# S5 scan of the hybrid SSD/S5 kernel: coarser stages beside the projection matmuls, and output products gathered two groups to a PSUM bank

A Trainium2 kernel in Tile, reviewed for correctness before it was run.

## The reference

~~~python
import math
import jax, jax.numpy as jnp
from jax import lax
import numpy as np
D_MODEL = 1024
BATCH = 1
SEQ = 1024
DEPTH = 1
DEC_BATCH = 8
DEC_SEQ = 8
PAST_LEN = 8192
PAGE_SIZE = 128
SSD_EXPAND = 2
SSD_WIDTH = SSD_EXPAND * D_MODEL
SSD_HEAD_DIM = 64
SSD_HEADS = SSD_WIDTH // SSD_HEAD_DIM
SSD_GROUPS = 8
SSD_HEADS_PER_GROUP = SSD_HEADS // SSD_GROUPS
SSD_STATE = 128
SSD_CONV = 4
SSD_CHUNK = 128
SSD_CONV_DIM = SSD_WIDTH + 2 * SSD_GROUPS * SSD_STATE
S5_WIDTH = D_MODEL
S5_GROUP_SIZE = 16
S5_GROUPS = S5_WIDTH // S5_GROUP_SIZE
S5_STATE = 64
DT_MIN = 0.001
DT_MAX = 0.1
NORM_EPS = 1e-6
PROJ_SIZES = (SSD_WIDTH, SSD_CONV_DIM, SSD_HEADS, S5_WIDTH, S5_WIDTH, D_MODEL, D_MODEL)
PROJ_DIM = sum(PROJ_SIZES)
kernel_name = 'hybrid_ssd_s5_gated_decode_step'
def rmsnorm(x, w):
    xf = x.astype(jnp.float32)
    xf = xf * lax.rsqrt(jnp.mean(xf * xf, axis=-1, keepdims=True) + NORM_EPS)
    return (xf * w.astype(jnp.float32)).astype(x.dtype)
def causal_conv(xbc, conv_state, w, b):
    full = jnp.concatenate([conv_state.astype(xbc.dtype), xbc], axis=1)
    y = lax.conv_general_dilated(full, w.astype(xbc.dtype)[:, None, :], window_strides=(1,),
                                 padding='VALID', dimension_numbers=('NWC', 'WIO', 'NWC'),
                                 feature_group_count=xbc.shape[-1])
    return y + b.astype(xbc.dtype), full[:, -(SSD_CONV - 1):]
def ssd_chunked(x, dt, A, B, C, init_state):
    b, L = x.shape[0], x.shape[1]
    G, R, P, N = SSD_GROUPS, SSD_HEADS_PER_GROUP, SSD_HEAD_DIM, SSD_STATE
    Q = min(SSD_CHUNK, L)
    nc = -(-L // Q)
    pad = nc * Q - L
    X = x.astype(jnp.float32) * dt[..., None]
    dA = dt * A
    Bf = B.astype(jnp.float32)
    Cf = C.astype(jnp.float32)
    if pad:
        X = jnp.pad(X, ((0, 0), (0, pad), (0, 0), (0, 0)))
        dA = jnp.pad(dA, ((0, 0), (0, pad), (0, 0)))
        Bf = jnp.pad(Bf, ((0, 0), (0, pad), (0, 0), (0, 0)))
        Cf = jnp.pad(Cf, ((0, 0), (0, pad), (0, 0), (0, 0)))
    X = X.reshape(b, nc, Q, G, R, P)
    dA = dA.reshape(b, nc, Q, G, R).transpose(0, 3, 4, 1, 2)
    Bc = Bf.reshape(b, nc, Q, G, N)
    Cc = Cf.reshape(b, nc, Q, G, N)
    A_cs = jnp.cumsum(dA, axis=-1)
    causal = jnp.tril(jnp.ones((Q, Q), dtype=bool))
    Lmat = jnp.exp(jnp.where(causal, A_cs[..., :, None] - A_cs[..., None, :], -jnp.inf))
    CB = jnp.einsum('bclgn,bcsgn->bgcls', Cc, Bc)
    Y_diag = jnp.einsum('bgcls,bgrcls,bcsgrp->bclgrp', CB, Lmat, X)
    decay_states = jnp.exp(A_cs[..., -1:] - A_cs)
    states = jnp.einsum('bclgn,bgrcl,bclgrp->bcgrpn', Bc, decay_states, X)
    s0 = init_state.astype(jnp.float32).reshape(b, 1, G, R, P, N)
    states = jnp.concatenate([s0, states], axis=1)
    cz = jnp.cumsum(jnp.pad(A_cs[..., -1], ((0, 0), (0, 0), (0, 0), (1, 0))), axis=-1)
    causal_c = jnp.tril(jnp.ones((nc + 1, nc + 1), dtype=bool))
    decay_chunk = jnp.exp(jnp.where(causal_c, cz[..., :, None] - cz[..., None, :], -jnp.inf))
    new_states = jnp.einsum('bgrzc,bcgrpn->bzgrpn', decay_chunk, states)
    Y_off = jnp.einsum('bclgn,bcgrpn,bgrcl->bclgrp', Cc, new_states[:, :-1], jnp.exp(A_cs))
    Y = (Y_diag + Y_off).reshape(b, nc * Q, SSD_HEADS, P)[:, :L]
    return Y, new_states[:, -1].reshape(b, SSD_HEADS, P, N)
def s5_scan(u, lam_re, lam_im, log_dt, B_re, B_im, C_re, C_im, D, s0_re, s0_im):
    b, L = u.shape[0], u.shape[1]
    f32 = jnp.float32
    lam = lax.complex(lam_re.astype(f32), lam_im.astype(f32))
    step = jnp.exp(log_dt.astype(f32))[:, None]
    A_bar = jnp.exp(lam * step)
    B_bar = ((A_bar - 1.0) / lam)[..., None] * lax.complex(B_re.astype(f32), B_im.astype(f32))
    uf = u.astype(f32)
    Bu = jnp.einsum('gpk,blgk->blgp', B_bar, uf.reshape(b, L, S5_GROUPS, S5_GROUP_SIZE))
    s0 = lax.complex(s0_re.astype(f32), s0_im.astype(f32))
    Bu = Bu.at[:, 0].add(A_bar * s0)
    A_seq = jnp.broadcast_to(A_bar, Bu.shape)
    def combine(e1, e2):
        a1, b1 = e1
        a2, b2 = e2
        return a2 * a1, a2 * b1 + b2
    _, states = lax.associative_scan(combine, (A_seq, Bu), axis=1)
    Cmat = lax.complex(C_re.astype(f32), C_im.astype(f32))
    y = jnp.einsum('gkp,blgp->blgk', Cmat, states).real.reshape(b, L, S5_WIDTH) + D.astype(f32) * uf
    final = states[:, -1]
    return y.astype(u.dtype), final.real, final.imag
def hybrid_layer(x, conv0, ssm0, re0, im0, norm_w, w_in, conv_w, conv_b, dt_bias, A_log, D_ssd,
                 ssd_norm_w, w_down_ssd, lam_re, lam_im, log_dt, B_re, B_im, C_re, C_im, D_s5,
                 w_glu, b_glu, w_down_s5, w_out):
    b, L = x.shape[0], x.shape[1]
    h = rmsnorm(x, norm_w)
    proj = h @ w_in.astype(h.dtype)
    splits = [int(i) for i in np.cumsum(PROJ_SIZES)[:-1]]
    z_ssd, xbc, dt_raw, u5, z5, g_a, g_b = jnp.split(proj, splits, axis=-1)
    xbc, new_conv = causal_conv(xbc, conv0, conv_w, conv_b)
    xbc = jax.nn.silu(xbc)
    xs, Bs, Cs = jnp.split(xbc, [SSD_WIDTH, SSD_WIDTH + SSD_GROUPS * SSD_STATE], axis=-1)
    xs = xs.reshape(b, L, SSD_HEADS, SSD_HEAD_DIM)
    Bs = Bs.reshape(b, L, SSD_GROUPS, SSD_STATE)
    Cs = Cs.reshape(b, L, SSD_GROUPS, SSD_STATE)
    dt = jax.nn.softplus(dt_raw.astype(jnp.float32) + dt_bias.astype(jnp.float32))
    A = -jnp.exp(A_log.astype(jnp.float32))
    y_ssd, new_ssm = ssd_chunked(xs, dt, A, Bs, Cs, ssm0)
    y_ssd = y_ssd + D_ssd.astype(jnp.float32)[:, None] * xs.astype(jnp.float32)
    yz = (y_ssd.reshape(b, L, SSD_WIDTH) * jax.nn.silu(z_ssd.astype(jnp.float32)))
    yz = yz.reshape(b, L, SSD_GROUPS, SSD_WIDTH // SSD_GROUPS)
    yz = yz * lax.rsqrt(jnp.mean(yz * yz, axis=-1, keepdims=True) + NORM_EPS)
    yz = (yz.reshape(b, L, SSD_WIDTH) * ssd_norm_w.astype(jnp.float32)).astype(x.dtype)
    y_a = yz @ w_down_ssd.astype(x.dtype)
    y5, new_re, new_im = s5_scan(u5, lam_re, lam_im, log_dt, B_re, B_im, C_re, C_im, D_s5, re0, im0)
    y5 = jax.nn.gelu(y5)
    y5 = y5 * jax.nn.sigmoid(y5 @ w_glu.astype(y5.dtype) + b_glu.astype(y5.dtype))
    y5 = y5 * jax.nn.silu(z5)
    y_b = y5 @ w_down_s5.astype(x.dtype)
    mix = jax.nn.sigmoid(g_a) * y_a + jax.nn.sigmoid(g_b) * y_b
    out = x + mix @ w_out.astype(x.dtype)
    return out, new_conv, new_ssm, new_re, new_im
def setup_inputs(seed: int = 0) -> dict:
    key = jax.random.key(seed)
    ks = iter(jax.random.split(key, 40))
    f32 = jnp.float32
    def nrm(shape, scale):
        return jax.random.normal(next(ks), shape, f32) * scale
    def unif(shape, lo, hi):
        return jax.random.uniform(next(ks), shape, f32, lo, hi)
    dt0 = jnp.exp(unif((DEPTH, SSD_HEADS), math.log(DT_MIN), math.log(DT_MAX)))
    return {
        'x_prompt': nrm((BATCH, SEQ, D_MODEL), 1.0),
        'x_sample': nrm((DEC_BATCH, DEC_SEQ, D_MODEL), 1.0),
        'state_conv': nrm((DEPTH, DEC_BATCH, SSD_CONV - 1, SSD_CONV_DIM), 1.0),
        'state_ssm': nrm((DEPTH, DEC_BATCH, SSD_HEADS, SSD_HEAD_DIM, SSD_STATE), 0.5),
        'state_s5_re': nrm((DEPTH, DEC_BATCH, S5_GROUPS, S5_STATE), 0.3),
        'state_s5_im': nrm((DEPTH, DEC_BATCH, S5_GROUPS, S5_STATE), 0.3),
        'norm_w': 1.0 + nrm((DEPTH, D_MODEL), 0.02),
        'w_in': nrm((DEPTH, D_MODEL, PROJ_DIM), D_MODEL ** -0.5),
        'conv_w': nrm((DEPTH, SSD_CONV, SSD_CONV_DIM), SSD_CONV ** -0.5),
        'conv_b': nrm((DEPTH, SSD_CONV_DIM), 0.02),
        'dt_bias': dt0 + jnp.log(-jnp.expm1(-dt0)),
        'A_log': jnp.log(unif((DEPTH, SSD_HEADS), 1.0, 16.0)),
        'D_ssd': 1.0 + nrm((DEPTH, SSD_HEADS), 0.02),
        'ssd_norm_w': 1.0 + nrm((DEPTH, SSD_WIDTH), 0.02),
        'w_down_ssd': nrm((DEPTH, SSD_WIDTH, D_MODEL), SSD_WIDTH ** -0.5),
        'lam_re': -0.5 + nrm((DEPTH, S5_GROUPS, S5_STATE), 0.01),
        'lam_im': math.pi * jnp.arange(S5_STATE, dtype=f32) + nrm((DEPTH, S5_GROUPS, S5_STATE), 0.01),
        'log_dt': unif((DEPTH, S5_GROUPS), math.log(DT_MIN), math.log(DT_MAX)),
        'B_re': nrm((DEPTH, S5_GROUPS, S5_STATE, S5_GROUP_SIZE), (2 * S5_GROUP_SIZE) ** -0.5),
        'B_im': nrm((DEPTH, S5_GROUPS, S5_STATE, S5_GROUP_SIZE), (2 * S5_GROUP_SIZE) ** -0.5),
        'C_re': nrm((DEPTH, S5_GROUPS, S5_GROUP_SIZE, S5_STATE), S5_STATE ** -0.5),
        'C_im': nrm((DEPTH, S5_GROUPS, S5_GROUP_SIZE, S5_STATE), S5_STATE ** -0.5),
        'D_s5': nrm((DEPTH, S5_WIDTH), 1.0),
        'w_glu': nrm((DEPTH, S5_WIDTH, S5_WIDTH), S5_WIDTH ** -0.5),
        'b_glu': nrm((DEPTH, S5_WIDTH), 0.02),
        'w_down_s5': nrm((DEPTH, S5_WIDTH, D_MODEL), S5_WIDTH ** -0.5),
        'w_out': nrm((DEPTH, D_MODEL, D_MODEL), D_MODEL ** -0.5),
        'final_norm_w': 1.0 + nrm((D_MODEL,), 0.02),
    }
def reference(x_prompt, x_sample, state_conv, state_ssm, state_s5_re, state_s5_im, norm_w, w_in,
              conv_w, conv_b, dt_bias, A_log, D_ssd, ssd_norm_w, w_down_ssd, lam_re, lam_im, log_dt,
              B_re, B_im, C_re, C_im, D_s5, w_glu, b_glu, w_down_s5, w_out, final_norm_w):
    def run(x, conv0, ssm0, re0, im0):
        convs, ssms, res, ims = [], [], [], []
        for l in range(DEPTH):
            x, c, s, r, i = hybrid_layer(
                x, conv0[l], ssm0[l], re0[l], im0[l], norm_w[l], w_in[l], conv_w[l], conv_b[l],
                dt_bias[l], A_log[l], D_ssd[l], ssd_norm_w[l], w_down_ssd[l], lam_re[l], lam_im[l],
                log_dt[l], B_re[l], B_im[l], C_re[l], C_im[l], D_s5[l], w_glu[l], b_glu[l],
                w_down_s5[l], w_out[l])
            convs.append(c)
            ssms.append(s)
            res.append(r)
            ims.append(i)
        return (rmsnorm(x, final_norm_w), jnp.stack(convs), jnp.stack(ssms),
                jnp.stack(res), jnp.stack(ims))
    bp = x_prompt.shape[0]
    zc = jnp.zeros((DEPTH, bp, SSD_CONV - 1, SSD_CONV_DIM), x_prompt.dtype)
    zs = jnp.zeros((DEPTH, bp, SSD_HEADS, SSD_HEAD_DIM, SSD_STATE), jnp.float32)
    z5 = jnp.zeros((DEPTH, bp, S5_GROUPS, S5_STATE), jnp.float32)
    y_prompt, conv_p, ssm_p, re_p, im_p = run(x_prompt, zc, zs, z5, z5)
    y_sample, conv_s, ssm_s, re_s, im_s = run(x_sample, state_conv, state_ssm, state_s5_re, state_s5_im)
    return (y_prompt, y_sample, conv_p, ssm_p, re_p, im_p, conv_s, ssm_s, re_s, im_s)
_first_inputs = setup_inputs
def setup_inputs(seed=0):
    import zlib
    import numpy as np
    out = dict(_first_inputs(seed))
    spreads = {}
    factors = {}
    for name, (base, spread) in spreads.items():
        noise = np.random.default_rng([zlib.crc32(name.encode()), seed]).standard_normal(out[name].shape)
        drawn = base * np.exp(spread * noise) if base else spread * noise
        out[name] = __import__('jax').numpy.asarray(drawn.astype(out[name].dtype))
    for name, factor in factors.items():
        out[name] = (out[name] * factor).astype(out[name].dtype)
    return out
_narrow_inputs = setup_inputs
def setup_inputs(seed=0):
    out = dict(_narrow_inputs(seed))
    wider = {'D_ssd': 12.0, 'ssd_norm_w': 6.32, 'lam_re': 4.77, 'b_glu': 12.0, 'final_norm_w': 3.5}
    for name, times in wider.items():
        mean = out[name].mean()
        out[name] = (mean + times * (out[name] - mean)).astype(out[name].dtype)
    return out
_drawn_inputs = setup_inputs
def setup_inputs(seed=0):
    import zlib
    import numpy as np
    out = dict(_drawn_inputs(seed))
    spreads = {}
    factors = {'b_glu': 4.568}
    for name, (base, spread) in spreads.items():
        noise = np.random.default_rng([zlib.crc32(name.encode()), seed]).standard_normal(out[name].shape)
        drawn = base * np.exp(spread * noise) if base else spread * noise
        out[name] = __import__('jax').numpy.asarray(drawn.astype(out[name].dtype))
    for name, factor in factors.items():
        out[name] = (out[name] * factor).astype(out[name].dtype)
    return out
~~~

## The kernel before

This version passed the check below.

Parts that the change does not touch are left out, as marked.

~~~python
import math
from contextlib import ExitStack
from itertools import chain
import numpy as np
import concourse.bacc as bacc
import concourse.bass as bass
import concourse.tile as tile
from concourse import mybir
from concourse.bass_utils import run_bass_kernel_spmd
F32 = mybir.dt.float32
F32R = mybir.dt.float32r
I32 = mybir.dt.int32
AF = mybir.ActivationFunctionType
ALU = mybir.AluOpType
MUL, ADD, SUB, MAX, MIN = ALU.mult, ALU.add, ALU.subtract, ALU.max, ALU.min
P = 128
TOK = 1088
BLOCKS = ((0, 512), (512, 288), (800, 288))
HALF, QTR = 544, 272
RAW, SQ = 4, 7
RATE_S5 = 1.57
BEFORE = (0, 0, 0, 0, 0, 0, 1, 1, 1, 1, 1, 1, 1, 1, 1, 1, 1, 1)
BESIDE = (2, 1, 1, 1, 2, 1, 1, 2, 1, 1, 3, 1, 2, 1, 1, 0, 2, 1)
AFTER = (2, 1, 2, 2, 1, 2, 2, 1, 2, 2, 1, 2, 3, 0, 0)
WARM = 8
EPS = 1e-6
NOSYNC = mybir.DependencyInfo(mybir.DependencyClass.NoSync, mybir.DependencyReason.DATA)
NEG = -1e30
STORES = {2: ((0, 2), (2, 4), (4, 6), (6, 8)), 5: ((0, 1), (5, 6), (1, 3), (6, 7), (3, 5), (7, 8))}
W_GLU, W_DS5, W_DSSD, W_OUT = 80, 88, 96, 112
C_ID, C_TRI, C_NEG, C_STRI, C_SNEG, C_SBLK, C_EYE, C_ONE, C_R4, C_S3, C_S4 = 0, 128, 256, 384, 448, 512, 576, 592, 720, 724, 728
NCONST = 760
K_NW, K_CW, K_CB, K_SNW, K_BG, K_DS, K_D5, K_DTB, K_AL, K_FW = 0, 8, 136, 168, 184, 192, 208, 216, 248, 280
NPACK = 288
class Ordered:
    def __init__(self, tc, engine):
        self.tc, self.engine, self.last, self.filler = tc, engine, None, None
        self.every, self.count = 1, 0
    def __getattr__(self, name):
        f = getattr(self.engine, name)
        def call(*args, **kw):
            ins = f(*args, **kw).ins
            if self.last is not None:
                self.tc.add_manual_dep(ins, self.last.name, NOSYNC, reason="order")
            self.last = ins
            self.count += 1
            if self.filler and self.count % self.every == 0:
                filler, self.filler = self.filler, None
                next(filler, None)
                self.filler = filler
        return call
class Kernel:
    def __init__(self, ctx, tc, a):
        self.ctx, self.tc, self.a, self.nc = ctx, tc, a, tc.nc
        self.n = 0
        self.pe = Ordered(tc, tc.nc.tensor)
        self.sync0 = Ordered(tc, tc.nc.sync)
        self.side = []
        self.credit = 0.0
        self.sums = self.s0 = None
    def pool(self, name, side=None, **kw):
        p = self.tc.tile_pool(name=name, bufs=1, side=side, reuse_waits="tile", **kw)
        return p
    def name(self, s):
        self.n += 1
        return f"{s}_{self.n}"
    def t(self, pool, shape, tag, bufs=1, dt=F32):
        return pool.tile(shape, dt, tag=tag, bufs=bufs, name=self.name(tag))
# ... lines 69 to 72 left out
    def psum(self, tag):
        bufs = {"d": 3, "t": 2, "y": 2, "s": 1}[tag]
        return self.pp.tile([P, 512], F32, tag=tag, bufs=bufs, name=self.name("ps" + tag))
# ... lines 76 to 91 left out
    def rsqrt(self, pool, v, shape, tag, V=None):
        for y in self.rsqrt_steps(pool, v, shape, tag, V or self.nc.vector):
            pass
        return y
    def weights(self, idx, sync=None, S=None, V=None, cut=0):
# ... lines 97 to 106 left out
    def split(w, S, V):
        hi, lo, raw = w
        S.copy(hi, raw)
        V.tensor_tensor(lo, raw, hi.bitcast(F32), op=SUB)
    def dense(self, idx, xh, xl, evac, blocks=BLOCKS, w=None, mid=None):
        wh, wl, _ = w or self.weights(idx)
        n = 8
        for bi, (b0, nb) in enumerate(blocks):
            ps = self.psum("d")
            for k in range(n):
                if mid and k == 4:
# ... lines 118 to 123 left out
    def drive(self, main, rate=0.0):
        for part in main:
            self.credit += next(rate, 1) if hasattr(rate, "__next__") else rate * (part or 1)
            while self.credit >= 1:
                self.credit -= 1
                self.stage()
    def stage(self):
        while self.side:
            try:
                next(self.side[0])
                return True
            except StopIteration:
                self.side.pop(0)
        return False
    def flush(self):
        while self.stage():
            pass
        self.credit = 0.0
    def cmul_steps(self, E, tmp, shape, ore, oim, ar, ai, br, bi, tag="cm"):
# ... lines 143 to 151 left out
    def cmul(self, *args, **kw):
        for _ in self.cmul_steps(*args, **kw):
            pass
    def setup(self):
        nc, ctx = self.nc, self.ctx
        self.cp = ctx.enter_context(self.pool("const", side="left"))
        self.wp = ctx.enter_context(self.pool("weights", side="left"))
        self.sg = ctx.enter_context(self.pool("stage", side="left"))
        self.pp = ctx.enter_context(self.pool("psum", space=bass.MemoryType.PSUM))
        self.dp = ctx.enter_context(self.tc.tile_pool(name="dram", bufs=1, space=bass.MemoryType.DRAM))
        self.cn = self.t(self.cp, [P, NCONST], "cn")
# ... lines 163 to 169 left out
        for nm, sh in (("cs", [32, TOK]), ("yz", [16, P, TOK]), ("ssq", [8, TOK]), ("rs", [8, TOK]),
                       ("dt", [P, TOK]), ("sz5", [8, P, TOK]), ("ta", [8, P, TOK]), ("tb", [8, P, TOK]), ("mb", [8, P, TOK])):
            self.d[nm] = [self.dp.tile(sh[1:], F32, tag=f"{nm}{i}", name=f"d_{nm}{i}") for i in range(sh[0])] \
                if len(sh) == 3 else self.dp.tile(sh, F32, tag=nm, name=f"d_{nm}")
    def zt(self):
        return self.t(self.sg, [P, 512], "zt", 3)
    def norm_in(self, tiles, dst, V, params):
        nc, a, pk = self.nc, self.a, self.pk
        S, G = Ordered(self.tc, nc.scalar), Ordered(self.tc, nc.gpsimd)
# ... lines 179 to 182 left out
        W = HALF // 4
# ... lines 184 to 186 left out
        def weight(j, cuts=(0, 8)):
            ws[j] = [self.t(self.wp, [P, 8, P], tag, 2, dt) for tag, dt in (("whi", F32R), ("wlo", F32R), ("raw", F32))]
            for k in zip(cuts, cuts[1:]):
                sync.dma_start(ws[j][2][:, slice(*k)], a["wt"][tiles[j]][:, slice(*k)])
                yield
        def weight_split(j, k0, k1):
            wh, wl, wr = (x[:, k0:k1] for x in ws[j])
            S.copy(wh, wr)
            V.tensor_tensor(wl, wr, wh.bitcast(F32), op=SUB)
        def product(j, h, k):
            wh, wl, _ = ws[j]
            for b in range(2):
                if k == 0:
                    bank[j, h, b] = self.psum("tdyddtyd"[4 * h + 2 * (j % 2) + b])
                for i, (l, m) in enumerate(((wh, self.hh), (wl, self.hh), (wh, self.hl))):
                    self.mm(bank[j, h, b][:, :QTR], l[:, k], m[k][:, part(h, b)], start=k + i == 0, stop=k == 7 and i == 2)
        def pair(j, h, lag):
            for k in range(8 + lag):
# ... lines 205 to 208 left out
                for jj, kk in ((j, k), (j + 1, k - lag)):
                    if kk == 7:
                        for b in range(2):
                            ps = bank[jj, h, b][:, :QTR]
                            if jj < RAW:
                                raw[jj, h, b] = self.t(p0, [P, QTR], "z", 12)
                                if jj < 2:
                                    S.copy(raw[jj, h, b], ps)
                                else:
                                    V.tensor_tensor(raw[jj, h, b], ps, rsb[:, part(h, b)], op=MUL)
# ... lines 219 to 221 left out
        def some(g, n):
            for _ in range(n):
                next(g, None)
        with ExitStack() as st:
            p0 = st.enter_context(self.pool("p0", side="left"))
# ... lines 227 to 229 left out
            S.activation(on, wu[:, :32], AF.Copy, bias=1.0)
            acc = [self.psum("s"), None]
            for _ in range(WARM):
                self.mm(acc[0][:, :P], wu, wu, start=True, stop=True)
            xr, sq, half = {}, {}, {}
            rsb = self.t(p0, [P, TOK], "rsb")
# ... lines 236 to 245 left out
            def add(h, ks):
                acc[h] = acc[h] or self.psum("s")
                for k in ks:
                    for j in range(4):
                        self.mm(acc[h][32 * j:32 * j + 32, :W], on, sq[h, k][:, W * j:W * j + W], start=k == 0, stop=k == 7)
            def norms(h):
                v = self.t(p0, [P, W], "v")
                V.tensor_scalar(v, acc[h][:, :W], 1.0 / 1024, EPS, op0=MUL, op1=ADD)
                rs = self.rsqrt(p0, v, [P, W], "r", V)
                half[h] = self.t(p0, [P, 4, W], "sq", SQ)
                V.tensor_tensor(half[h], rs.unsqueeze(1).to_broadcast([P, 4, W]),
                                self.cn[:, C_R4:C_R4 + 4].unsqueeze(2).to_broadcast([P, 4, W]), op=MUL)
            def spread(h, b):
                ps = self.psum("s")
                self.mm(ps[:, :QTR], self.ones, half[h][:, 2 * b:2 * b + 2].rearrange("p j w -> p (j w)"), start=True, stop=True)
                S.copy(rsb[:, part(h, b)], ps[:, :QTR])
            def steps(h, b, tag):
                ps = self.psum(tag)[:, :QTR]
                for k in range(8):
                    j = k % 4
# ... lines 266 to 298 left out
            load(0, 0)
            next(w0)
            load(0, 1)
            next(w0)
            for k in range(2, 8):
                if k == 3:
# ... lines 305 to 318 left out
            for k in range(2, 8):
                if k == 4:
                    S.copy(ws[1][0], ws[1][2])
                split_hi(k, 0)
                split_lo(k, 0)
# ... lines 324 to 333 left out
            A = pair(0, 0, 4)
# ... lines 335 to 341 left out
            some(weight(3), 1)
            next(params)
            gt = gates(0, (0, 1))
            A = pair(0, 1, 4)
# ... lines 346 to 369 left out
            A = pair(2, 0, 4)
# ... lines 371 to 382 left out
            A = pair(2, 1, 4)
# ... lines 384 to 403 left out
        for h in range(2):
            yield from pair(4, h, 4)
    def decays(self, p):
        nc, pk, cn = self.nc, self.pk, self.cn
        V, S = nc.vector, nc.scalar
        W = 288
# ... lines 410 to 415 left out
        yield
        ps = self.psum("t")
        for c in range(9):
            n = P if c < 8 else 64
            self.mm(ps[:n, c * 32:(c + 1) * 32], dts[:, c * P:c * P + n], self.cn[:, C_S4:C_S4 + 32], start=True, stop=True)
        dt = self.dt
        bc = lambda c0: pk[:, c0:c0 + 32].unsqueeze(1).to_broadcast([P, 9, 32])
# ... lines 423 to 488 left out
    def conv_tile(self, p, idx, mt, out):
        nc = self.nc
        V, S, G = nc.vector, nc.scalar, nc.gpsimd
# ... lines 492 to 495 left out
        def evac(bi, b0, nb, ps):
            if bi < 2:
                S.copy(xp[:, 3 + b0:3 + b0 + nb], ps)
            else:
# ... lines 500 to 505 left out
                W = 1112
# ... lines 507 to 528 left out
    def silu_out(self, idx, dst, cut=0):
        w = self.weights(idx, cut=cut)
        yield from self.dense(idx, self.hh, self.hl, lambda bi, b0, nb, ps: self.silu_evac(dst, b0, ps), w=w)
    def tanh_out(self, idx, dst):
        nc = self.nc
        def evac(bi, b0, nb, ps):
            th = self.zt()
            nc.scalar.activation(th[:, :nb], ps, AF.Tanh, scale=0.5)
            nc.sync.dma_start(dst[:, b0:b0 + nb], th[:, :nb])
        yield from self.dense(idx, self.hh, self.hl, evac)
    def ssd(self, p, g, xcs, szs):
        nc, a = self.nc, self.a
        V, S, G = nc.vector, nc.scalar, nc.gpsimd
# ... lines 542 to 551 left out
        def prepare(c):
            smp = c == 8
            L = 64 if smp else P
# ... lines 555 to 565 left out
            else:
                xs = [s[:, cl] for s in (x0, x1, Bc, Cc)]
            pt = self.psum("t")
            for j in range(3):
                self.tr(pt[:L, j * P:(j + 1) * P], xs[j], self.ident)
            self.mm(pt[:L, 384:384 + L], xs[2], xs[3], start=True, stop=True)
            m = self.t(p, [P, 4, L], "msk", 2)
            ng = self.cn[:64, C_SNEG:C_SNEG + 64] if smp else self.neg
# ... lines 574 to 577 left out
            if not smp:
                S.copy(bt, pt[:, 256:384])
            xdt = self.t(p, [P, 256], "xdt", 2)
            V.tensor_tensor(h4(xdt[:L]), h4(pt[:L, :256]), self.dt[:L, hc:hc + 4].unsqueeze(2).to_broadcast([L, 4, 64]), op=MUL)
# ... lines 582 to 589 left out
        def stack(h, bs, xd):
            own, other, last = (slice(32 * q, 32 * q + 32) for q in (h, 1 - h, 2))
            b3, x3 = self.t(p, [P, P], "b3", 2, F32R)[:96], self.t(p, [P, 256], "x3", 2, F32R)[:96]
            S.copy(b3[own], bs[own])
            S.copy(b3[last], bs[own])
            V.tensor_tensor(b3[other], bs[own], b3[own].bitcast(F32), op=SUB)
            S.copy(x3[own], xd[own])
            S.copy(x3[other], xd[own])
            V.tensor_tensor(x3[last], xd[own], x3[own].bitcast(F32), op=SUB)
            bx = self.t(p, [96, 4, P], "bx", 2, F32R)
# ... lines 600 to 602 left out
        def earlier():
            C = chunk[8][3][3]
            ps = self.psum("s")
            for b in range(8):
                self.mm(ps[32 * (b % 4):32 * (b % 4) + 32, 256 * (b // 4):256 * (b // 4) + 256],
                        C[:, 32 * (b // 4):32 * (b // 4) + 32], s0[:, b], start=True, stop=True)
            past = self.t(p, [P, 2, 4, 64], "bca", 2)
            V.tensor_tensor(past, ps.rearrange("p (b h q) -> p b h q", b=2, h=4),
# ... lines 611 to 614 left out
            return past
        def outputs(c, past=None):
            L, hc, cl, xs, ea, m, bt, xdt, xd, bx = chunk[c]
            smp = c == 8
            for q in range(2):
                yp = self.psum("y")
                two = [(2 * q + hh, yp[64 * hh:64 * hh + 64, :L]) for hh in range(2)]
                hs = lambda h: slice(64 * h, 64 * h + 64)
                for h, o in two:
                    self.mm(o, xdt[:L, hs(h)], m[:L, h], start=True, stop=c == 0)
                if smp:
                    for b in range(2):
                        for h, o in two:
                            self.mm(o[:, 32 * b:32 * b + 32], past[:, b, h],
                                    self.cn[:, :160].rearrange("p (j c) -> p j c", c=40)[:, :, :8], start=False, stop=b == 1)
                elif c > 0:
                    for h, o in two:
                        self.mm(o, state[0][:, hs(h)], ea[:, h], start=False, stop=True)
                V.scalar_tensor_tensor(ys[q][:, cl], xs[q], self.pk[:, K_DS + 2 * g + q:K_DS + 2 * g + q + 1], yp[:, :L], op0=MUL, op1=ADD)
            if not smp:
                sp = self.psum("s")
                self.mm(sp[:, :256], bt, xd, start=True, stop=True)
                new = self.t(p, [P, 256], "st", 2)
                if c == 0:
# ... lines 639 to 646 left out
        def round_(r):
            bx, x3 = chunk[8][-1][r]
            for tag, b in ((("s", 0), ("t", 2)), (("y", 0), ("y", 2)))[r]:
                sp = self.psum(tag)
                for j in range(2):
                    self.mm(sp[:, 256 * j:256 * j + 256], bx[:, b + j], x3, start=True, stop=True)
                sv = s0[:, 4 * r + b:4 * r + b + 2].rearrange("p b q -> p (b q)")
                V.tensor_tensor(sv, sv, sp, op=ADD)
# ... lines 655 to 658 left out
        if self.sums:
            self.sums()
            yield
        outputs(8, past)
        yield
        for r in range(2):
# ... lines 665 to 670 left out
        for c in range(8):
            if c < 7:
                prepare(c + 1)
                yield
            outputs(c)
            yield
        for q in range(2):
# ... lines 678 to 683 left out
        def sums():
            ps = self.psum("s")
            for j in range(4):
                for q in range(n):
                    self.mm(ps[32 * j:32 * j + 32, :272], self.ones[:, :32], xcs[q][:, 272 * j:272 * j + 272], start=q == 0, stop=q == n - 1)
            r = self.zt()[:, :272]
            S.copy(r, ps[:, :272])
            for j in range(4):
                nc.sync.dma_start(self.d["ssq"][g:g + 1, 272 * j:272 * j + 272], r[32 * j:32 * j + 1])
        self.sums = sums
    def s5_params(self, p, px, V):
        nc, a = self.nc, self.a
        G = nc.gpsimd
# ... lines 697 to 741 left out
        yield
        step, _ = yield from exp(x, 32, "ex1", False)
        ar = tm("ar")
        V.tensor_tensor(ar[:, :32], lr, step, op=MUL)
# ... lines 746 to 750 left out
        yield
        mag, magm1 = yield from exp(ar, 64, "ex2", True)
        two_pi = 2 * np.pi
        c1 = 6.28125
        c2 = float(np.float32(np.floor((two_pi - c1) * 2 ** 22) / 2 ** 22))
        c3 = float(np.float32(two_pi - c1 - c2))
        def reduce(x):
# ... lines 758 to 762 left out
            for c in (c1, c2, c3):
                V.scalar_tensor_tensor(x, n, -c, x, op0=MUL, op1=ADD)
                yield
        yield from reduce(ang[:, :32])
        V.tensor_scalar(ang[:, 32:], ang[:, :32], 8.0, None, op0=MUL)
        yield
        yield from reduce(ang[:, 32:])
        h, h2, sn, cs = tm("h"), tm("h2"), tm("sn"), tm("cs")
        V.tensor_scalar(h, ang, 0.5, None, op0=MUL)
# ... lines 772 to 819 left out
        cf = tm("cf")
        yield from self.cmul_steps(V, px, [P, 32], cf[:, :32], cf[:, 32:], m_re, a_im[:, :32], il[:, :32], il[:, 32:])
        b3 = lambda x, n=16: x.unsqueeze(2).to_broadcast([P, 32, n])
        self.bb = self.t(p, [P, 2, 32, 16], "bb")
        yield from self.cmul_steps(V, px, [P, 32, 16], self.bb[:, 0], self.bb[:, 1], b3(cf[:, :32]), b3(cf[:, 32:]), bp[:, 0], bp[:, 1])
        ap = self.ap = self.t(p, [P, 2, 32, 9], "ap")
        V.memset(ap[:, 0, :, 0], 1.0)
# ... lines 827 to 834 left out
        for lo, n in ((1, 1), (2, 2), (4, 3)):
            yield from self.cmul_steps(V, px, [P, 32, n], ap[:, 0, :, lo + 1:lo + 1 + n], ap[:, 1, :, lo + 1:lo + 1 + n],
                      ap[:, 0, :, 1:1 + n], ap[:, 1, :, 1:1 + n], b3(ap[:, 0, :, lo], n), b3(ap[:, 1, :, lo], n))
        self.apr = self.t(p, [P, 2, 32, 8], "apr")
# ... lines 839 to 850 left out
        for n in (1, 2, 4, 8):
            yield from self.cmul_steps(V, px, [P, 32, n], e1[:, 0, :, n:2 * n], e1[:, 1, :, n:2 * n], e1[:, 0, :, :n], e1[:, 1, :, :n],
                      b3(e1[:, 0, :, n - 1], n), b3(e1[:, 1, :, n - 1], n))
        V.memset(e16[:, 0, :, 0], 1.0)
# ... lines 855 to 859 left out
        for lo, hi, n, o in ((1, 1, 1, 2), (1, 2, 1, 3), (2, 2, 1, 4), (1, 4, 3, 5)):
            yield from self.cmul_steps(V, px, [P, 32, n], e16[:, 0, :, o:o + n], e16[:, 1, :, o:o + n], e16[:, 0, :, lo:lo + n], e16[:, 1, :, lo:lo + n],
                      b3(e16[:, 0, :, hi], n), b3(e16[:, 1, :, hi], n))
        self.fin = self.t(p, [P, 2, 32, 9], "fin")
    def u_tile(self, p, i):
        nc = self.nc
        S = nc.scalar
        ub = self.t(p, [P, 8, 136], "ub", 1)
        def evac(bi, b0, nb, ps):
            npr = min(nb, 1024 - b0)
            S.copy(ub[:, :, 8 + b0 // 8:8 + (b0 + npr) // 8], ps[:, :npr].rearrange("p (c j) -> p j c", j=8))
            if npr < nb:
                S.copy(ub[:, :, 0:8], ps[:, npr:].rearrange("p (c j) -> p j c", j=8))
                nc.sync.dma_start(self.ud[i].rearrange("(j k) g c -> (k g) j c", j=8), ub)
        yield from self.dense(48 + i, self.hh, self.hl, evac)
    def s5(self, p):
        nc, a = self.nc, self.a
        V, S, G = nc.vector, nc.scalar, nc.gpsimd
        B = [dict() for _ in range(9)]
        def kernels(i):
# ... lines 880 to 882 left out
            gd = self.dp.tile([P, 240], F32, tag=f"gd{i}", name=f"d_gd{i}")
# ... lines 884 to 886 left out
            CA = self.t(p, [P, 2, 4, 9, 16], "CA", 3)
# ... lines 888 to 895 left out
            V.scalar_tensor_tensor(f(CA[:, 1]), f(t1), -1.0, f(t2), op0=MUL, op1=SUB)
            b["CA"] = CAf = CA.rearrange("p r q t k -> p r q (t k)")
            bd = self.t(p, [P, 2, 4, 32], "bd")
            G.memset(bd, 0.0)
            G.tensor_copy(bd[:64, :, :, 0:16], bb[:64])
            G.tensor_copy(bd[64:, :, :, 16:32], bb[64:])
            Bs = b["Bs"] = self.t(p, [P, 2, 4, 8, 16], "Bs")
            B4 = lambda x: x.unsqueeze(2).to_broadcast([P, 4, 8, 16])
            self.cmul(V, p, [P, 4, 8, 16], Bs[:, 0], Bs[:, 1], A4(apr[:, 0], 8), A4(apr[:, 1], 8), B4(bb[:, 0]), B4(bb[:, 1]))
            yield
            kp = self.psum("t")
            for q in range(4):
                for r in range(2):
                    self.mm(kp[32 * q:32 * q + 32, :P], bd[:, r, q], CAf[:, r, q, :P], start=r == 0, stop=r == 1)
            gb = self.t(p, [P, 240], "gb")
            G.memset(gb[:, :112], 0.0)
            V.scalar_tensor_tensor(gb[:, 112:128], self.cn[:, C_EYE:C_EYE + 16], self.pk[:, K_D5 + i:K_D5 + i + 1], kp[:, :16], op0=MUL, op1=ADD)
            V.tensor_copy(gb[:, 128:], kp[:, 16:P])
            nc.sync.dma_start(gd, gb)
            bT = b["bT"] = self.t(p, [P, 2, 4, P], "bT")
            for r in range(2):
                ps = self.psum(("t", "s")[r])
                for q in range(4):
                    self.tr(ps[:, q * P:(q + 1) * P], Bs[:, r, q].rearrange("p j k -> p (j k)"), self.ident)
                S.copy(bT[:, r].rearrange("p q m -> p (q m)"), ps)
            yield
            Tp = b["Tp"] = self.t(p, [P, 8, P], "Tp", 2)
            for j in range(8):
                nc.sync.dma_start(Tp[16 * j:16 * j + 16], gd.rearrange("(g k) c -> k g c", g=8)[:, :, 112 - 16 * j:240 - 16 * j])
        def inputs(i):
            b = B[i]
            ps4 = slice(4 * i, 4 * i + 4)
            U = b["U"] = self.t(p, [P, 8, 136], "U", 2)
            nc.sync.dma_start(U, self.ud[i])
            tb = self.t(p, [P, 2, 4, 8, 16], "tb")
            X4 = lambda x: x.unsqueeze(3).to_broadcast([P, 4, 8, 16])
            Y4 = lambda x: x.unsqueeze(2).to_broadcast([P, 4, 8, 16])
            self.cmul(V, p, [P, 4, 8, 16], tb[:, 0], tb[:, 1], X4(self.e16[:, 0, ps4]), X4(self.e16[:, 1, ps4]),
                      Y4(self.e1[:, 0, ps4]), Y4(self.e1[:, 1, ps4]))
            tv = tb.rearrange("p r q a b -> p r q (a b)")
            yield
            bs = self.t(p, [P, 2, 4, 136], "bs")
            for q2 in range(2):
                for r in range(2):
                    ps = self.psum("yt"[q2])
                    for qq in range(2):
                        q = 2 * q2 + qq
                        for e in range(2):
                            self.mm(ps[64 * e:64 * e + 64, 136 * qq:136 * qq + 136], b["bT"][:, r, q, 64 * e:64 * e + 64],
                                    U[:, 2 * q + e], start=True, stop=True)
                    S.copy(bs[:, r, 2 * q2:2 * q2 + 2].rearrange("p q c -> p (q c)"), ps[:, :272])
                yield
            br = self.t(p, [P, 2, 4, P], "br")
            bpr = bs[:, :, :, 8:]
            for o, x, y, op in ((0, 0, 1, ADD), (1, 1, 0, SUB)):
                t1, t2 = self.t(p, [P, 4, P], "ca1"), self.t(p, [P, 4, P], "ca2")
                V.tensor_tensor(t1, bpr[:, x], tv[:, 0], op=MUL)
                V.tensor_tensor(t2, bpr[:, y], tv[:, 1], op=MUL)
                V.tensor_tensor(br[:, o], t1, t2, op=op)
            sc = self.t(p, [P, 2, 4, P], "sc")
            for q in range(4):
                r8 = self.r8[:, 4 * i + q:4 * i + q + 1].to_broadcast([P, P])
                for r in range(2):
                    V.tensor_tensor_scan(sc[:, r, q], r8, br[:, r, q], 0.0, op0=MUL, op1=ADD)
            Sb = b["Sb"] = self.t(p, [P, 2, 4, 137], "Sb", 2)
            for r in range(2):
                G.tensor_copy(Sb[:, r, :, 0:8], self.st0[:, r, ps4])
                G.memset(Sb[:, r, :, 8:9], 0.0)
            so = Sb[:, :, :, 9:]
            self.cmul(V, p, [P, 4, P], so[:, 0], so[:, 1], sc[:, 0], sc[:, 1], tv[:, 0], tv[:, 1], tag="ca")
            G.tensor_copy(self.fin[:, :, ps4, 8], Sb[:, :, :, 136])
            a8 = lambda r: self.ap[:, r, ps4, 8].unsqueeze(2).to_broadcast([P, 4, 8])
            s0 = self.st0[:, :, ps4]
            fs = self.t(p, [P, 2, 4, 8], "fs")
            self.cmul(G, p, [P, 4, 8], fs[:, 0], fs[:, 1], a8(0), a8(1), s0[:, 0], s0[:, 1], tag="cf")
            for r in range(2):
                G.tensor_tensor(self.fin[:, r, ps4, 0:8], fs[:, r], bs[:, r, :, 0:8], op=ADD)
        def outputs(i):
            b = B[i]
            yb = self.t(p, [P, 8, 136], "yb")
            CAf, Tp, U, Sb = b["CA"], b["Tp"], b["U"], b["Sb"]
            for q in range(4):
                ps = [self.psum("yt"[q % 2]) for _ in range(2)]
                for e in range(2):
                    self.mm(ps[e][:, :136], Tp[:, 2 * q + e], U[:, 2 * q + e], start=True, stop=False)
                for r in range(2):
                    for e in range(2):
                        rs = slice(64 * e, 64 * e + 64)
                        self.mm(ps[e][:, :136], CAf[rs, r, q, 16:], Sb[rs, r, q, :136], start=False, stop=r == 1)
                for e in range(2):
                    S.copy(yb[:, 2 * q + e], ps[e][:, :136])
                yield
            nc.sync.dma_start(self.yd[i], yb)
        def run(g, n=99):
            for _, _ in zip(range(n), g):
                yield
        ker = [kernels(i) for i in range(8)]
        next(ker[0])
        yield
        yield from run(ker[0])
        for i in range(9):
            if i < 8:
                inp = inputs(i)
                next(inp)
                if i < 7:
                    next(ker[i + 1])
                yield
                yield from run(inp, 2)
                for _ in inp:
                    pass
                yield
            if i:
                yield from outputs(i - 1)
            if i < 7:
                yield from run(ker[i + 1])
        nc.sync.dma_start(a["s5o"], self.fin)
    def gelu_tile(self, p, i):
        nc = self.nc
        V, S = nc.vector, nc.scalar
        yl = self.t(p, [P, 8, 136], "yl", 2)
        nc.sync.dma_start(yl, self.yd[i].rearrange("(i k) g c -> (k g) i c", i=8))
        yg = self.t(p, [P, TOK], "yg", 2)
        S.activation(yg[:, :1024].rearrange("p (c j) -> p j c", j=8), yl[:, :, 8:], AF.Gelu_apprx_tanh)
        S.activation(yg[:, 1024:].rearrange("p (c j) -> p j c", j=8), yl[:, :, :8], AF.Gelu_apprx_tanh)
        S.copy(self.yh[i], yg)
        V.tensor_tensor(self.yl[i], yg, self.yh[i].bitcast(F32), op=SUB)
    def glu(self, p, gh, gl):
        nc, pk = self.nc, self.pk
        V, S, G = nc.vector, nc.scalar, nc.gpsimd
        bh = self.t(p, [P, 8], "bh")
        V.tensor_scalar(bh, pk[:, K_BG:K_BG + 8], 0.5, None, op0=MUL)
        for m in range(8):
            sz = self.t(p, [P, TOK], "sz", 2)
            nc.sync.dma_start(sz, self.d["sz5"][m])
            y = self.t(p, [P, TOK], "y", 1)
            G.tensor_tensor(y, self.yh[m].bitcast(F32), self.yl[m].bitcast(F32), op=ADD)
            G.tensor_tensor(sz, sz, y, op=MUL)
            def evac(bi, b0, nb, ps):
                sl = slice(b0, b0 + nb)
                t = self.zt()[:, :nb]
                S.activation(t, ps, AF.Tanh, scale=0.5, bias=bh[:, m:m + 1])
                V.scalar_tensor_tensor(t, t, 1.0, sz[:, sl], op0=ADD, op1=MUL)
                S.activation(gh[m][:, sl], t, AF.Copy, scale=0.25)
                V.scalar_tensor_tensor(gl[m][:, sl], t, 0.25, gh[m][:, sl].bitcast(F32), op0=MUL, op1=SUB)
            yield from self.dense(W_GLU + m, self.yh, self.yl, evac)
    def down_s5(self, gh, gl):
        nc = self.nc
        for m in range(8):
            def evac(bi, b0, nb, ps):
                sl = slice(b0, b0 + nb)
                tb = self.zt()[:, :nb]
                nc.sync.dma_start(tb, self.d["tb"][m][:, sl])
                nc.vector.scalar_tensor_tensor(tb, tb, 1.0, ps, op0=ADD, op1=MUL)
                nc.sync.dma_start(self.d["mb"][m][:, sl], tb)
            yield from self.dense(W_DS5 + m, gh, gl, evac)
    def group_norms(self, p):
        nc = self.nc
        V = nc.vector
        v = self.t(p, [P, 68], "gv")
        flat = lambda d: d.rearrange("g t -> (g t)").rearrange("(p c) -> p c", c=68)
        nc.sync.dma_start(v, flat(self.d["ssq"]))
        V.tensor_scalar(v, v, 1.0 / 256, EPS, op0=MUL, op1=ADD)
        r = self.rsqrt(p, v, [P, 68], "gn")
        nc.sync.dma_start(flat(self.d["rs"]), r)
    def yn_block(self, p, t0, hs, ls):
        nc = self.nc
        V, S = nc.vector, nc.scalar
        for k in range(16):
            if k % 2 == 0:
                rb = self.t(p, [P, HALF], "rb", 2)
                nc.sync.dma_start(rb, self.d["rs"][k // 2:k // 2 + 1, t0:t0 + HALF].partition_broadcast(P).rearrange("p o t -> p (o t)"))
            yz = self.t(p, [P, HALF], "yz", 3)
            nc.sync.dma_start(yz, self.d["yz"][k][:, t0:t0 + HALF])
            V.scalar_tensor_tensor(yz, yz, self.pk[:, K_SNW + k:K_SNW + k + 1], rb, op0=MUL, op1=MUL)
            h, l = self.t(p, [P, HALF], "ynh", 16, F32R), self.t(p, [P, HALF], "ynl", 16, F32R)
            S.copy(h, yz)
            V.tensor_tensor(l, yz, h.bitcast(F32), op=SUB)
            hs.append(h)
            ls.append(l)
            yield
    def down_ssd(self, p, t0, yn, mh, ml):
        nc = self.nc
        V, S = nc.vector, nc.scalar
        for m in range(8):
            ta, mb = self.t(p, [P, HALF], "ta", 2), self.t(p, [P, HALF], "mb", 2)
            nc.sync.dma_start(ta, self.d["ta"][m][:, t0:t0 + HALF])
            nc.sync.dma_start(mb, self.d["mb"][m][:, t0:t0 + HALF])
            ps = [self.psum("d") for _ in range(2)]
            for half in range(2):
                wh, wl, _ = self.weights(W_DSSD + 2 * m + half)
# ... lines 1086 to 1097 left out
    def out_proj(self, p, t0, mh, ml, last):
        nc, a = self.nc, self.a
        V, S, G = nc.vector, nc.scalar, nc.gpsimd
# ... lines 1101 to 1105 left out
        W = QTR // 4
        todo = []
        sync = Ordered(self.tc, nc.sync)
        if last:
            V, S = Ordered(self.tc, V), Ordered(self.tc, S)
        def add(q, sqs):
            acc[q] = self.psum("y")
            for sq in sqs:
                for j in range(4):
                    self.mm(acc[q][32 * j:32 * j + 32, :W], self.ones[:, :32], sq[:, W * j:W * j + W],
                            start=sq is sqs[0], stop=sq is sqs[-1])
        def norm(q):
            v = self.t(p, [P, W], "fv", 2)
            V.tensor_scalar(v, acc[q][:, :W], 1.0 / 1024, EPS, op0=MUL, op1=ADD)
            for rs in self.rsqrt_steps(p, v, [P, W], "fr", V):
                yield
            ex[q] = self.t(p, [P, 4, W], "fx", 2)
            V.tensor_tensor(ex[q], rs.unsqueeze(1).to_broadcast([P, 4, W]),
                            self.cn[:, C_R4:C_R4 + 4].unsqueeze(2).to_broadcast([P, 4, W]), op=MUL)
        def spread(q):
            rp[q] = self.psum("t")
            self.mm(rp[q][:, :QTR], self.ones, ex[q].rearrange("p j w -> p (j w)"), start=True, stop=True)
        def result(q, n):
            rc = self.zt()
            if n > 2:
                S.copy(rc[:, :QTR], rp[q][:, :QTR])
            for i in range(n):
                o = xo[q][:, i]
                V.scalar_tensor_tensor(o, o, self.pk[:, K_FW + i:K_FW + i + 1], rp[q][:, :QTR], op0=MUL, op1=MUL)
            if n == 2:
                S.copy(rc[:, :QTR], rp[q][:, :QTR])
            for i in range(n, 8):
                o = xo[q][:, i]
# ... lines 1139 to 1146 left out
        for m, q in order:
            if m not in ws:
                ws[m] = self.weights(W_OUT + m)
            def evac(_, b0, nb, ps):
                o = xo[q][:, m]
                V.tensor_tensor(o, o, ps, op=ADD)
                for _ in chain(*first):
                    pass
                sq = total[q] if m == 0 else self.zt()
                S.activation(sq[:, :nb], o, AF.Square)
# ... lines 1157 to 1162 left out
            def mid():
                add(*todo.pop())
                first.append(norm(0))
                for _ in zip(range(5), first[0]):
                    pass
            yield from self.dense(None, mh, ml, evac, blocks=((QTR * q, QTR),), w=ws[m], mid=mid if last and (m, q) == (6, 1) else None)
        def end():
            if last:
# ... lines 1171 to 1173 left out
            for q in (1,) if last else (0, 1):
                for _ in norm(q):
                    pass
                yield
                spread(q)
                result(q, 5)
        self.ending = end()
    def build(self):
# ... lines 1182 to 1185 left out
        self.ud = [self.dp.tile([P, 8, 136], F32, tag=f"ud{i}", name=f"d_ud{i}") for i in range(8)]
        self.yd = [self.dp.tile([P, 8, 136], F32, tag=f"yd{i}", name=f"d_yd{i}") for i in range(8)]
        p = left.enter_context(self.pool("s5", side="left"))
        V = Ordered(self.tc, nc.vector)
        with ExitStack() as sx:
            params = self.s5_params(p, sx.enter_context(self.pool("s5x", side="left")), V)
            start = self.norm_in([56 + m for m in range(6)], self.d["sz5"], V, params)
            next(start)
            self.side = [params]
            self.drive(start, 1)
# ... lines 1196 to 1199 left out
        for i in range(8):
            if i == 0:
                self.side = [self.s5(py)]
            self.drive(self.u_tile(py, i), RATE_S5 if i else 0.67)
            if i == 0:
                self.credit = -1.0
        for m in range(8):
            self.drive(self.tanh_out(64 + m, self.d["ta"][m]), RATE_S5)
        self.flush()
        left.close()
        p = left.enter_context(self.pool("ssd", side="left"))
        self.cso = self.t(p, [P, 32, 9, 3], "cso")
        dec = self.decays(p)
        next(dec)
        nc.sync.dma_start(self.cso, a["cst"])
        self.cwh = self.pk[:, K_CW:K_CW + 160]
        nc.vector.tensor_scalar(self.cwh, self.cwh, 0.5, None, op0=MUL)
        dec = self.decays(p)
        next(dec)
        self.side = [dec]
        for g in range(8):
# ... lines 1221 to 1292 left out
_PERM = (np.arange(8)[:, None, None] * 128 + np.arange(8)[None, None, :] * 16 + np.arange(16)[None, :, None]).reshape(-1)
def _tiles(w):
    K, M = w.shape
# ... lines 1296 to 1339 left out
_OUTS = {"y": (P, 8, TOK), "conv": (P, 32, 9, 3), "ssm_p": (8, P, 256), "ssm_s": (8, P, 8, 256), "s5o": (P, 2, 32, 9)}
# ... lines 1341 to 1352 left out
def kernel(**inputs):
    arrays = {k: np.ascontiguousarray(v) for k, v in host_in(**inputs).items()}
    nc = bacc.Bacc("TRN2", target_bir_lowering=False, num_devices=1)
    a = {k: nc.dram_tensor(k, v.shape, mybir.dt.from_np(v.dtype), kind="ExternalInput").ap() for k, v in arrays.items()}
    for k, s in _OUTS.items():
        a[k] = nc.dram_tensor(k, s, F32, kind="ExternalOutput").ap()
# ... lines 1359 to 1363 left out
~~~

## The change

The change makes the S5 side work coarser. `inputs` loses its inner yields, `outputs` becomes a plain function that counts as one stage, and `RATE_S5` falls from 1.57 to 0.72 to match the smaller number of stages. In `outputs`, the two groups of each pair now share one PSUM bank, columns 0:136 and 136:272. One ScalarE copy then evacuates 272 columns where two copies took 136 each, and the eight full-height Toeplitz products are issued before the state products.

~~~diff
--- before.py
+++ after.py
@@ -17,9 +17,9 @@
 TOK = 1088
 BLOCKS = ((0, 512), (512, 288), (800, 288))
 HALF, QTR = 544, 272
 RAW, SQ = 4, 7
-RATE_S5 = 1.57
+RATE_S5 = 0.72
 BEFORE = (0, 0, 0, 0, 0, 0, 1, 1, 1, 1, 1, 1, 1, 1, 1, 1, 1, 1)
 BESIDE = (2, 1, 1, 1, 2, 1, 1, 2, 1, 1, 3, 1, 2, 1, 1, 0, 2, 1)
 AFTER = (2, 1, 2, 2, 1, 2, 2, 1, 2, 2, 1, 2, 3, 0, 0)
 WARM = 8
@@ -943,9 +943,8 @@
                         for e in range(2):
                             self.mm(ps[64 * e:64 * e + 64, 136 * qq:136 * qq + 136], b["bT"][:, r, q, 64 * e:64 * e + 64],
                                     U[:, 2 * q + e], start=True, stop=True)
                     S.copy(bs[:, r, 2 * q2:2 * q2 + 2].rearrange("p q c -> p (q c)"), ps[:, :272])
-                yield
             br = self.t(p, [P, 2, 4, P], "br")
             bpr = bs[:, :, :, 8:]
             for o, x, y, op in ((0, 0, 1, ADD), (1, 1, 0, SUB)):
                 t1, t2 = self.t(p, [P, 4, P], "ca1"), self.t(p, [P, 4, P], "ca2")
@@ -973,42 +972,39 @@
         def outputs(i):
             b = B[i]
             yb = self.t(p, [P, 8, 136], "yb")
             CAf, Tp, U, Sb = b["CA"], b["Tp"], b["U"], b["Sb"]
+            ps = [self.psum("yt"[q // 2]) for q in range(4)]
             for q in range(4):
-                ps = [self.psum("yt"[q % 2]) for _ in range(2)]
                 for e in range(2):
-                    self.mm(ps[e][:, :136], Tp[:, 2 * q + e], U[:, 2 * q + e], start=True, stop=False)
+                    self.mm(ps[q][:, 136 * e:136 * e + 136], Tp[:, 2 * q + e], U[:, 2 * q + e], start=e == 0, stop=False)
+            for q in range(4):
                 for r in range(2):
                     for e in range(2):
                         rs = slice(64 * e, 64 * e + 64)
-                        self.mm(ps[e][:, :136], CAf[rs, r, q, 16:], Sb[rs, r, q, :136], start=False, stop=r == 1)
-                for e in range(2):
-                    S.copy(yb[:, 2 * q + e], ps[e][:, :136])
-                yield
+                        self.mm(ps[q][:, 136 * e:136 * e + 136], CAf[rs, r, q, 16:], Sb[rs, r, q, :136], start=False, stop=r == 1)
+                S.copy(yb[:, 2 * q:2 * q + 2].rearrange("p e c -> p (e c)"), ps[q][:, :272])
             nc.sync.dma_start(self.yd[i], yb)
-        def run(g, n=99):
-            for _, _ in zip(range(n), g):
-                yield
         ker = [kernels(i) for i in range(8)]
-        next(ker[0])
-        yield
-        yield from run(ker[0])
+        for _ in range(2):
+            next(ker[0])
+            yield
         for i in range(9):
             if i < 8:
+                next(ker[i], None)
                 inp = inputs(i)
                 next(inp)
                 if i < 7:
                     next(ker[i + 1])
                 yield
-                yield from run(inp, 2)
-                for _ in inp:
-                    pass
+                next(inp, None)
                 yield
             if i:
-                yield from outputs(i - 1)
+                outputs(i - 1)
+                yield
             if i < 7:
-                yield from run(ker[i + 1])
+                next(ker[i + 1])
+                yield
         nc.sync.dma_start(a["s5o"], self.fin)
     def gelu_tile(self, p, i):
         nc = self.nc
         V, S = nc.vector, nc.scalar
~~~

## The check

The check is the build for the chip, then a run in the instruction-level simulator with its race detector on. The run must end, and the outputs must be finite and agree with the reference within bounds. The ways it can end:

A. it passes
B. a data race: two accesses to the same memory (SBUF, PSUM or DRAM) that nothing orders, a PSUM bank conflict among them
C. a semaphore race: a wait that different increments can meet, or an increment or clear that is not ordered with a wait and can change what the wait sees
D. deadlock or hang: instructions wait on each other for ever, whether the build finds the cycle, the simulator stops, or the run times out
E. NaN or inf turns up in an output or on the way
F. wrong values: finite, but they differ from the reference by more than the check allows
G. a read of memory that was never written or still holds another tile's data, or an access out of bounds
H. the build refuses the kernel: no space, an operand or instruction that the hardware rules do not allow, or a check of the builder such as low-precision accumulation
I. the chip stops the program with an error

## The review, before the run

**Generator bookkeeping.** `kernels` shows two yields, so it has three segments: CA/Bs, kp/bT and Tp. `ker[0]` is advanced twice before the loop, and `next(ker[i], None)` then runs the Tp segment. Each later kernel gets `next(ker[i + 1])` twice in trip i and its Tp segment at the top of trip i+1. `inputs` has one yield left, so `next(inp)` and `next(inp, None)` exhaust it. `outputs` has no yield left and is called as a function. `b["Tp"]`, `b["U"]` and `b["Sb"]` are all set before `outputs(i)`. Safe.

**DRAM order of `ud[i]`.** `inputs(i)` must be emitted after the store in `u_tile(i)`.
- The old s5 had 2 + 32 + 32 + 7 = 73 yields; 73/1.57 is about 46 parts. This fits 16 tiles of three blocks, 48 parts.
- The new one has 2 + 16 + 8 + 7 = 33 yields; 33/0.72 is about 46 parts.
- Tile 0 at 0.67 gives two stages (2.01), both on `ker[0]`, as before. Credit is then set to -1.
- Parts 4 to 6 bring credit to 0.02, 0.59 and 1.16, so `inputs(0)` starts at part 6. `ud[0]` was stored by part 3.
- Stages 4, 5 and 6 fall at parts 7, 9 and 10, so `inputs(1)` is at part 10 and `ud[1]` was stored by part 6.
- Each later trip takes 4/0.72 = 5.6 parts against three per u tile, so the margin grows. `flush()` drains the tail.

**SBUF slots.** Relative order within s5 is unchanged.
- `Tp` (2): Tp(i+1) follows `outputs(i-1)`.
- `bT` (1): bT(i+1) follows the rest of `inputs(i)`.
- `CA` (3), `U` (2) and `Sb` (2) each reuse a slot whose last reader was emitted a trip earlier.
- `yb` (1) waits for its store to `yd`. Safe.

**PSUM slots.** `ps = [self.psum("yt"[q // 2]) for q in range(4)]` holds two y and two t tiles at once, exactly the buffers of those tags. Earlier y and t tiles have their evacuations already emitted. No yield lies inside `outputs`, and the dense products use tag d. No circular wait appears.

**Written bits.** `start=e == 0` clears the bits of the whole 2 KiB bank over all four quadrants, because the Tp product writes 128 partitions. The e=1 product has `start=False`; it finds its columns 136:272 clear and overwrites. This is the shared-bank idiom described in the Trainium skill, "PSUM — Partial Sum Buffer". It needs e=0 before e=1, and the `Ordered` PE stream should supply that order. No second start hits the bank. The state products accumulate on set bits, and the sum order per element is unchanged.

**Stop flags.** `stop=r == 1` falls on e=0 before e=1's last product in the same bank. The chip ignores it. A strict group check could object: the SSD path already reads columns 0:32 whose last product had no stop, so such a check is not evidently per element, and the stop on e=0 may count for e=1's columns too.

**Evacuation.** `yb[:, 2 * q:2 * q + 2]` merges two contiguous runs of 136 to 272, matching `ps[q][:, :272]`. The copy depends on all six products of that bank, and PE then moves to another bank.

**Least trusted place.** `CAf[rs, r, q, 16:]` has K = 64 at partitions 0 or 64, so e=0 and e=1 use different PE row tiles. The old code sent them to separate banks through `ps[e]`. They now alternate back to back into one bank and the same quadrants. The same skill page says that writes from different row tiles of one tiling mode into one bank and quadrant collide on silicon. The column ranges are disjoint and the instructions share one in-order engine. An access-based race detector therefore sees ordered, non-overlapping writes; one that models row-tile concurrency would report a bank conflict. No line of the kernel closes this, so it is a real hardware concern even if the simulator accepts it.

Chances: A 0.60, B 0.22, C 0.01, D 0.03, E 0.02, F 0.03, G 0.04, H 0.04, I 0.01.

Forecast: A

## The result

The version failed with a data race.

~~~text
PsumBankConflict: PSUM bank conflict (core 0): PE WRITE(psy_399_2447) and the earlier PE WRITE(psy_399_2447) both use PSUM bank 6, partitions 0-31, and nothing orders them: the earlier instruction is PE instruction #1213 and engine PE is only synchronized with PE instructions through #1180. PSUM collision: two Tensor Engine matmuls from different row tiles (stationary operands at SBUF partitions 0 and 64, tiling mode 64x128) write the same PSUM bank quadrant (partitions 0-127 and 0-127) without ordering. The PE array runs different row tiles of one tiling mode concurrently; on trn2 this is NRT error 1004 (PSUM_COLLISION) at 4 or more fp32 columns per matmul and silently wrong sums at 1-2 columns. Order the two with a semaphore wait, or put them on different banks. (neuron-cc's scheduler fences such pairs, in a pass concourse does not run; Tile serializes the accesses to each PSUM bank.)
Prior Instruction I-2459 :  PE Matmult out=[dt.float32@psy_399_2447_set:[[512, 128], [1, 136]]] in=[dt.float32@Sb_330_2093_set:[[1096, 64], [1, 136]], dt.float32@CA_272_1798_set+16:[[1152, 64], [1, 128]]] start_tensor_calc=False stop_tensor_calc=False tile_size=(64, 128) tile_position=(0, 0) 
Current Instruction I-2460 :  PE Matmult out=[dt.float32@psy_399_2447_set+136:[[512, 128], [1, 136]]] in=[dt.float32@Sb_330_2093_set+70144:[[1096, 64], [1, 136]], dt.float32@CA_272_1798_set+73744:[[1152, 64], [1, 128]]] start_tensor_calc=False stop_tensor_calc=False tile_size=(64, 128) tile_position=(64, 0) 
~~~

## The repair

A later version passed the same check. Against the failing version:

~~~diff
--- before.py
+++ after.py
@@ -967,28 +967,31 @@
             s0 = self.st0[:, :, ps4]
             fs = self.t(p, [P, 2, 4, 8], "fs")
             self.cmul(G, p, [P, 4, 8], fs[:, 0], fs[:, 1], a8(0), a8(1), s0[:, 0], s0[:, 1], tag="cf")
             for r in range(2):
                 G.tensor_tensor(self.fin[:, r, ps4, 0:8], fs[:, r], bs[:, r, :, 0:8], op=ADD)
         def outputs(i):
             b = B[i]
             yb = self.t(p, [P, 8, 136], "yb")
             CAf, Tp, U, Sb = b["CA"], b["Tp"], b["U"], b["Sb"]
-            ps = [self.psum("yt"[q // 2]) for q in range(4)]
+            ps = [self.psum("yt"[n // 2]) for n in range(4)]
+            half = lambda q, e: ps[2 * (q // 2) + e][:, 136 * (q % 2):136 * (q % 2) + 136]
             for q in range(4):
                 for e in range(2):
-                    self.mm(ps[q][:, 136 * e:136 * e + 136], Tp[:, 2 * q + e], U[:, 2 * q + e], start=e == 0, stop=False)
+                    self.mm(half(q, e), Tp[:, 2 * q + e], U[:, 2 * q + e], start=q % 2 == 0, stop=False)
             for q in range(4):
                 for r in range(2):
                     for e in range(2):
                         rs = slice(64 * e, 64 * e + 64)
-                        self.mm(ps[q][:, 136 * e:136 * e + 136], CAf[rs, r, q, 16:], Sb[rs, r, q, :136], start=False, stop=r == 1)
-                S.copy(yb[:, 2 * q:2 * q + 2].rearrange("p e c -> p (e c)"), ps[q][:, :272])
+                        self.mm(half(q, e), CAf[rs, r, q, 16:], Sb[rs, r, q, :136], start=False, stop=r == 1 and q % 2 == 1)
+                if q % 2:
+                    for e in range(2):
+                        S.copy(yb[:, 2 * q - 2 + e:2 * q + 1 + e:2], ps[q - 1 + e][:, :272].rearrange("p (q c) -> p q c", q=2))
             nc.sync.dma_start(self.yd[i], yb)
         ker = [kernels(i) for i in range(8)]
         for _ in range(2):
             next(ker[0])
             yield
         for i in range(9):
             if i < 8:
                 next(ker[i], None)
                 inp = inputs(i)
~~~

## Which parts matter

Each of these was run through the same check:

- only the part of the repair at lines 976 to 979 (from `ps = [self.psum("yt"[q // 2]) for q in range(4)]`) of the failing version: failed with a data race, as before

## Why

The fault is the placement of the state products in `outputs`. They were written as `self.mm(ps[q][:, 136 * e:136 * e + 136], CAf[rs, r, q, 16:], Sb[rs, r, q, :136], start=False, stop=r == 1)`, with `rs = slice(64 * e, 64 * e + 64)`.

For e=0 the operands lie on partitions 0-63, and for e=1 on partitions 64-127. Each product therefore uses one half of the array's rows: `tile_size=(64, 128)` at `tile_position=(0, 0)` and at `tile_position=(64, 0)`. Both write all 128 output partitions. With `ps[q]` for both values of e, they share one bank.

The offsets in the message identify the pair:
- `CA` holds 2·4·9·16 = 1152 elements per partition. Offset 16 is r=0, q=0, column 16. Offset 73744 = 64·1152 + 16 is the same place at partition 64.
- `Sb` holds 2·4·137 = 1096 per partition, and 70144 = 64·1096.
- The outputs are columns 0:136 and 136:272 of one y tile, in bank 6.

So the pair is e=0 and e=1 of r=0, q=0, issued one directly after the other. The names do not give the trip over i.

The columns are disjoint, but the tool judges by bank and quadrant. The earlier write is PE instruction #1213, and PE is "only synchronized with PE instructions through #1180". No completed wait covers it. `Ordered` adds only `NOSYNC` edges, which fix issue order and add no wait. The next pairs in the loop alternate the row tiles in the same way.

The version before kept the two apart: `ps` held two tiles per q, and e selected the tile.

The repair's `half` chooses bank `2 * (q // 2) + e` and column half `q % 2`. Among the state products, row tile 0 now writes only `ps[0]` and `ps[2]`, and row tile 64 only `ps[1]` and `ps[3]`. Consecutive writes from different row tiles always hit different banks. This cures the conflict instead of hiding it, and each bank still carries two 136-column results.

The partial run shows which lines do not suffice. Lines 976 to 979 are the allocation, `half` and the Tp product. With those alone the state products still went to `ps[q]` for both e, and the race remained. The Tp products have K = 128, one row tile, and are not the conflicting pair. Moving the state products is the essential step.

The other lines follow from it. The Tp product must move along, because otherwise the q=0, e=1 state product would add onto the q=1, e=0 Tp result (not run). `start=q % 2 == 0` keeps a single clear per bank, on its first product. The strided copy after odd q sends each bank to `yb` entries 2q-2+e and 2q+e. The new `stop` condition marks the last products of a bank; no run shows whether it was needed.

`RATE_S5`, the removed yields and the stage order are the same in the passing version, so they do not cause the fault by themselves.

The evidence does not settle why the build put no wait between two PE writes to one bank, although the message says the builder serializes them. Nor does it show whether the failing layout's values would have been right, since the check stopped first.

## On a chip

Yes, it would do harm. The Trainium skill's page "PSUM — Partial Sum Buffer" reports, as measured on trn2, that two TensorE writes from different row tiles of one tiling mode into one bank and quadrant raise `PSUM_COLLISION` (error 1004) at four or more fp32 columns per matmul; these have 136. This exact kernel was not run on a chip.

## The review in hindsight

The review named the cause exactly and chose another letter. It saw that e=0 and e=1 "now alternate back to back into one bank and the same quadrants", quoted the old `ps[e]`, cited the collision rule and called this the least trusted place. It then gave B 0.22 and forecast A.

The step that went wrong is: "The column ranges are disjoint and the instructions share one in-order engine. An access-based race detector therefore sees ordered, non-overlapping writes". The review did add that a detector which models row-tile concurrency would report a bank conflict, but its forecast rested on two things it had not checked. One is that the detector works by address, although the rule just cited is by bank and quadrant. The other is that one engine's issue order counts as ordering.

The code spoke against the second point. `Ordered` passes `NOSYNC` to `add_manual_dep`, so it adds no wait. The cited rule also concerns two writes of the same engine, so sharing one in-order engine could not close it. The review itself wrote "No line of the kernel closes this"; an open suspicion backed by a measured rule should have outweighed a guess about the checker.

Its bookkeeping of generators, slots and DRAM order raised nothing that the runs contradict: the passing repair keeps those parts.

## What to carry to other kernels

When results are packed into fewer PSUM banks, list for each bank the operand start partitions of every matmul that writes it. If matmuls of one tiling mode with K below 128 start at different partitions and share a bank and quadrant, they can conflict even on disjoint columns unless a wait or an explicit drain orders them; issue order on TensorE is not enough. Pack results of the same row tile together and give different row tiles different banks, as the repair does.
